# A change to a kernel

A Trainium2 kernel in raw Bass. Each change is traced through the code before it is run; then its result is given, and at the end why.

## The inputs

From the reference program:

~~~python
D_MODEL = 1024
BATCH = 1
SEQ = 512
DEPTH = 1
HEAD_DIM = 64
RWKV_HEADS = 8
RWKV_WIDTH = RWKV_HEADS * HEAD_DIM
DECAY_LORA = 32
AAA_LORA = 32
ATTN_HEADS = 8
ATTN_WIDTH = ATTN_HEADS * HEAD_DIM
MIX_WIDTH = RWKV_WIDTH + ATTN_WIDTH
Q_RANK = 256
KV_RANK = 128
IDX_HEADS = 4
IDX_DIM = 64
TOPK_MAX = 256
Q_BLOCK = 128
NORM_EPS = 1e-6
LN_EPS = 1e-5
GN_EPS = 64e-5
SHIFT_SIZES = [RWKV_WIDTH, RWKV_WIDTH, RWKV_WIDTH, DECAY_LORA, AAA_LORA]
SHIFT_COLS = sum(SHIFT_SIZES)
IN_SIZES = [SHIFT_COLS, RWKV_WIDTH, Q_RANK, KV_RANK, IDX_DIM, IDX_HEADS, ATTN_WIDTH]
IN_COLS = sum(IN_SIZES)
SHIFT_SPLITS = np.cumsum(SHIFT_SIZES)[:-1].tolist()
IN_SPLITS = np.cumsum(IN_SIZES)[:-1].tolist()
D_A = D_MODEL
K_A = 3
D_B = D_MODEL
K_B = 31
N_MEM = 256
N_HEADS = 4
HEAD_DIM_2 = D_MODEL // N_HEADS
D_ATT = N_HEADS * HEAD_DIM_2
N_BRANCH = 3
D_FF = 2816
K_F = 3
EPS = 1e-6
IN_SPLITS_2 = (3 * D_A, 3 * D_A + 2 * D_B, 3 * D_A + 2 * D_B + D_ATT)
_drawn_inputs = setup_inputs
def setup_inputs(seed=0):
    out = dict(first_inputs(seed))
    for name, value in second_inputs(seed + 1).items():
        if name != "x":
            out[name + "_2"] = value
    return out
def setup_inputs(seed=0):
    import zlib
    import numpy as np
    out = dict(_drawn_inputs(seed))
    spreads = {}
    factors = {'k_k': 200.0,
     'gn_b': 5.464,
     'q_norm_g': 4.515,
     'kv_norm_g': 7.221,
     'kidx_g': 4.918,
     'kidx_b': 8.0,
     'norm_mix_g_2': 2.976,
     'norm_mem_g_2': 25.097,
     'b_gate_2': 8.0,
     'conv_b_bias_2': 18.218,
     'ln_b_g_2': 63.256,
     'ln_b_b_2': 64.0,
     'norm_ffn_g_2': 13.893,
     'norm_final_g_2': 22.62,
     'w_up': 2.744,
     'gn_g': 3.164}
    for name, (base, spread) in spreads.items():
        noise = np.random.default_rng([zlib.crc32(name.encode()), seed]).standard_normal(out[name].shape)
        drawn = base * np.exp(spread * noise) if base else spread * noise
        out[name] = __import__('jax').numpy.asarray(drawn.astype(out[name].dtype))
    for name, factor in factors.items():
        out[name] = (out[name] * factor).astype(out[name].dtype)
    return out
~~~

## The kernel

This version passes the check below. Parts that the changes do not touch are left out, as marked.

~~~python
from contextlib import ExitStack
import numpy as np
import concourse.bass as bass
from concourse import mybir
F32 = mybir.dt.float32
F32R = mybir.dt.float32r
ALU = mybir.AluOpType
ACT = mybir.ActivationFunctionType
X_AXIS = mybir.AxisListType.X
P = 128
D = 1024
T = 512
CH = D // P
NT = T // P
HD = 64
NH = 8
NI = NH // 2
# ... lines 18 to 20 left out
FC = FF // P
# ... lines 22 to 29 left out
BLK = 32
# ... lines 31 to 34 left out
    def add(what, i, pieces, nk=CH, k0=0):
# ... lines 36 to 87 left out
_at = 0
for _name, _rows in PARAM_ROWS:
    PARAM_AT[_name] = _at
# ... lines 91 to 96 stand in the diff
def quarter(n):
    return slice(BLK * n, BLK * n + BLK)
def build(nc, dram, out):
# ... lines 100 to 102 left out
    with ctx:
        base = -(-nc.sbuf_base // 32) * 32
        def at(name, offset, shape, dt=F32):
            return nc.alloc_sbuf_tensor_at(name, [P] + shape, dt, offset=base + offset)
        sems = {}
        def sem(name):
            if name not in sems:
                sems[name] = ctx.enter_context(nc.semaphore(name))
            return sems[name]
# ... lines 112 to 117 left out
        ident = at("ident", 114688, [P])
        ones = at("ones", 115200, [P])
        par = at("par", 115712, [PARAM_COLS])
        misc = at("misc", 118272, [128])
        S0 = 118784
# ... lines 123 to 125 left out
        pair_ones = at("pair_ones", S0, [P])
        mask_ar = at("mask_ar", S0 + 512, [2, P])
# ... lines 128 to 135 left out
        gate_a = at("gate_a", R0 + 49152, [NI, T])
        lora = at("lora", R0 + 57344, [T])
        prep = [at(f"prep{j}", R0 + 59392 + 2080 * j, [4 * 129 + 4]) for j in range(4)]
# ... lines 139 to 156 left out
        u_dia = at("u_dia", 98304, [NQ, BLK])
        inv_dia = at("inv_dia", S0 + 1536, [NQ, BLK])
        invT_dia = at("invT_dia", 106496, [NQ, BLK])
        u_blk = at("u_blk", 106496, [BLK, BLK])
        m_blk = at("m_blk", 110592, [BLK, BLK])
# ... lines 162 to 175 left out
        v_tok = at("v_tok", 49152, [NT, T])
        prob_at = [[0, 5120], [10240, 57344]]
# ... lines 178 to 183 stand in the diff
        op2_lo = at("op2_lo", R0 + 16384, [CH, T], F32R)
        mem_tok = at("mem_tok", 16384, [2, D])
# ... lines 186 to 204 left out
        pad_b = [at(f"pad_b{s}", S0 + 2304 * s, [KB - 1 + T]) for s in range(2)]
        conv_f = [[at("conv_f00", S0, [T]), at("conv_f01", S0 + 2048, [T])], [at("conv_f10", S0 + 4096, [T]), tmp[0]]]
# ... lines 207 to 215 left out
        negmax = misc[:, 41:49]
        sums = misc[:, 49:57]
        rsum = misc[:, 57:65]
        mid = misc[:, 81:85]
# ... lines 220 to 238 left out
        def take(eng, key):
            b, n = seq[key]
            eng.wait_ge(full[b], n + 1)
            return ps[b]
        def evac(ins, key):
            ins.then_inc(free[seq[key][0]], 1)
        def evacuated(eng, key):
            b, n = seq[key]
            eng.wait_ge(free[b], n + 1)
# ... lines 248 to 262 left out
        def _(pe):
            turn, ring = [0], list(range(BANKS))
            def bank(key):
                b = ring[turn[0] % len(ring)]
                turn[0] += 1
                assert key not in seq, key
                seq[key] = b, used[b]
                used[b] += 1
                if used[b] > 1:
                    pe.wait_ge(free[b], used[b] - 1)
                return ps[b]
            def done(ins, key):
                ins.then_inc(full[seq[key][0]], 1)
# ... lines 276 to 452 left out
            def decay_and_rate(i):
                b = bank(("z", i))
                done(nc.tensor.matmul(b[:, :], lora[0:32, i * P:i * P + P], tmp[2][0:32, 0:T], start=True, stop=True), ("z", i))
                b = bank(("a", i))
                done(nc.tensor.matmul(b[:, :], lora[32:64, i * P:i * P + P], tmp[2][32:64, 0:T], start=True, stop=True), ("a", i))
            def norms_spread(i):
                b = bank(("kkr", i))
                pe.wait_ge(sem("kk_tok_ready"), 1)
                for c in range(NT):
                    for odd in range(2):
                        n = 2 * NT * i + 2 * c + odd
                        mm = nc.tensor.matmul(b[HD * odd:HD * odd + HD, c * P:c * P + P], kk_tok[:, n:n + 1].to_broadcast([P, HD]),
                                              ident[:, :], start=True, stop=True)
                done(mm, ("kkr", i))
            def key_bonus(i):
                b = bank(("bonus", i))
                pe.wait_ge(sem("rk_ready"), i + 1)
                done(nc.tensor.matmul(b[:, :], pair_ones[:, :], prep[3][:, 0:T], start=True, stop=True), ("bonus", i))
            unit_tiles("ga", 0, oh, ol)
            pe.wait_ge(sem("lora_loaded"), 16)
            decay_and_rate(0)
            norms_spread(0)
            unit_tiles("ga", 1, oh, ol)
            key_bonus(0)
            def head_inputs(p):
                b = bank(("q", p))
                for m in range(2):
                    mm = nc.tensor.matmul(b[:, :], wuq[:, m, p * P:p * P + P], qd[:, m, :], start=m == 0, stop=m == 1)
                done(mm, ("q", p))
                b = bank(("k2", p))
                done(nc.tensor.matmul(b[:, :], wuk[:, p * P:p * P + P], ckv[:, :], start=True, stop=True), ("k2", p))
            def head_values():
                for k in range(NT):
                    b = bank(("vt", k))
                    done(nc.tensor.matmul(b[:, :], ckv[:, k * P:k * P + P], wuv[:, :], start=True, stop=True), ("vt", k))
            def scores(p):
                evacuated(pe, ("q", p))
                evacuated(pe, ("k2", p))
                for j, qs in enumerate(((0, 1), (2,), (3,))):
                    bs = [bank(("s", p, odd, j)) for odd in range(2)]
                    for q in qs:
                        o = slice(SCORE_AT[q][1], SCORE_AT[q][1] + P * (q + 1))
                        for odd in range(2):
                            rows = slice(HD * odd, HD * odd + HD)
                            mm = nc.tensor.matmul(bs[odd][:, o], qT[p % 2][rows, q * P:q * P + P], kT[p % 2][rows, 0:P * (q + 1)],
# ... lines 498 to 517 stand in the diff
                    for k in range(NT):
                        evacuated(pe, ("vt", k))
                for odd, q in TILES:
                    evacuated(pe, ("pT", p, odd, q))
                b = bank(("o", p))
                for k in range(NT):
                    for odd in range(2):
                        h = 2 * p + odd
# ... lines 526 to 531 stand in the diff
                bs = [bank(("U", i, odd)) for odd in range(2)]
                for c in range(NT):
                    for odd in range(2):
# ... lines 535 to 540 left out
                for c in range(NT):
                    for n in range(4):
                        for odd in range(2):
                            rows, ts = slice(HD * odd, HD * odd + HD), slice(c * P + BLK * n, c * P + BLK * n + BLK)
                            mm = nc.tensor.matmul(bs[odd][quarter(n), c * BLK:c * BLK + BLK], bt[rows, i, ts],
# ... lines 546 to 552 left out
            def value_grams(c):
                cs = chunk(c)
                for i2 in range(2):
                    bs = [bank(("gk", c, odd, i2)) for odd in range(2)]
                    for n in range(2):
                        for odd in range(2):
                            i = 2 * i2 + n
                            mm = nc.tensor.matmul(bs[odd][:, n * 256:n * 256 + 256], kt[head_rows(odd), i, cs],
                                                  ar[head_rows(odd), i, :, cs], start=True, stop=True)
                            if n == 1:
                                done(mm, ("gk", c, odd, i2))
# ... lines 564 to 577 left out
            def token_major(c):
                cs = chunk(c)
                for what, src in (("tv", vf), ("tk", kt), ("tb", bt)):
                    if what != "tb" or c < NT - 1:
                        transposes((what, c), [src[:, i, cs] for i in range(NI)])
# ... lines 583 to 591 left out
            def output_gram(c):
                cs = chunk(c)
                bs = [bank(("rb", c, odd)) for odd in range(2)]
                for i in range(NI):
                    for odd in range(2):
                        mm = nc.tensor.matmul(bs[odd][:, i * P:i * P + P], bt[head_rows(odd), i, cs], ar[head_rows(odd), i, 1, cs],
                                              start=True, stop=True)
                        if i == NI - 1:
                            done(mm, ("rb", c, odd))
            def side_products(half):
                bs = [bank((name, half)) for name in ("zA", "zB")]
                for j in range(16):
                    q = 16 * half + j
                    for n, name in ((0, "zA"), (2, "zB")):
                        mm = nc.tensor.matmul(bs[n // 2][quarter(n + 1), BLK * j:BLK * j + BLK], up[quarter(n), q, quarter(n + 1)],
# ... lines 607 to 609 left out
            def side_blocks(half):
# ... lines 611 to 613 left out
                for j in range(16):
                    q, cols = 16 * half + j, slice(BLK * j, BLK * j + BLK)
# ... lines 616 to 624 left out
            def upper_halves(c):
                evacuated(pe, ("mT", c // 2))
                pe.wait_ge(sem("invT_placed"), 2)
                b = bank(("z6", c))
                for h in range(NH):
                    q = NH * c + h
                    mm = nc.tensor.matmul(b[HD:P, HD * h:HD * h + HD], up[0:HD, q, HD:P], invT[0:HD, q, :], start=True, stop=True)
                done(mm, ("z6", c))
            def corners(c):
                evacuated(pe, ("z6", c))
                evacuated(pe, ("mB", c // 2))
                pe.wait_ge(sem("inv_hi_placed"), 2)
                b = bank(("m6", c))
                for h in range(NH):
                    q = NH * c + h
# ... lines 640 to 693 stand in the diff
                    evacuated(pe, ("rb", c, odd))
                b = bank(("yT", c, half))
# ... lines 696 to 930 left out
        def _(sp):
# ... lines 932 to 952 left out
            dw = sem("dsa_w")
# ... lines 954 to 969 left out
        def _(pool):
# ... lines 971 to 975 left out
            nc.gpsimd.memset(ones[:, :], 1.0).then_inc(sem("consts"), 1)
# ... lines 977 to 1000 left out
            def split_lo(u):
# ... lines 1002 to 1005 left out
                nc.gpsimd.tensor_tensor(w_lo[u % 2][:, 0:nk, :], w_raw[u % 2][:, 0:nk, :],
                                        w_hi[u % 2][:, 0:nk, :].bitcast(F32), ALU.subtract).then_inc(lo_ready, 1)
            for u in range(FIRST_POOL_UNIT, first_phase2_unit):
                split_lo(u)
            for i in range(NI):
                e_up = tmp[1][:, 0:516].rearrange("p (c t) -> p c t", c=NT)[:, :, 1:P + 1]
                pool.wait_ge(sem("exps"), 2 * i + 2)
                pool.wait_ge(sem("b_ready"), i + 1)
                nc.gpsimd.tensor_tensor(bt[:, i, :].rearrange("p (c t) -> p c t", c=NT),
                                        prep[1][:, 0:T].rearrange("p (c t) -> p c t", c=NT), e_up, ALU.mult)\
                    .then_inc(sem("bk_decayed"), 1)
                k = kt[:, i, :].rearrange("p (c t) -> p c t", c=NT)
                filled(pool, ("bonus", i))
                nc.gpsimd.tensor_tensor(k, k, e_up, ALU.mult).then_inc(sem("bk_decayed"), 1)
# ... lines 1020 to 1039 left out
        def _(act):
# ... lines 1041 to 1065 left out
            for c in range(CH):
# ... lines 1067 to 1071 left out
                A(raw_hi[:, c, :], x_res[:, c, :], ACT.Copy, scale=gain[:, c:c + 1]).then_inc(sem("x0_hi"), 1)
# ... lines 1073 to 1090 left out
            for m in range(2):
                evacuated(act, ("qd", 0, m))
                A(prep[m][:, 0:T], qd[:, m, :], ACT.Square).then_inc(sem("sq_q"), 1)
            hi_chunks((2, 3), "xn")
            evacuated(act, ("kvi", 0, 0))
            A(prep[2][:, 0:T], ckv[:, :], ACT.Square).then_inc(sem("sq_kv"), 1)
# ... lines 1097 to 1102 left out
            A(tmp[2][:, 0:T], prep[3][:, 0:T], ACT.Copy, scale=omm[:, 12:13]).then_inc(sem("unshifted"), 1)
# ... lines 1104 to 1106 left out
            A(prep[3][:, 0:T], kidx[:, :], ACT.Square).then_inc(sem("ki_sq"), 1)
# ... lines 1108 to 1112 left out
            def unshifted(key, dst, col):
                A(dst, take(act, key)[:, :], ACT.Copy, scale=omm[:, col:col + 1]).then_inc(sem("unshifted"), 1)
# ... lines 1115 to 1124 left out
            for half in range(2):
# ... lines 1126 to 1140 left out
                for i in (2 * half, 2 * half + 1):
                    evacuated(act, ("k", half, i - 2 * half))
                    A(kk_sq[:, i, :], kt[:, i, :], ACT.Square, scale=pcol("k_k", i)).then_inc(sem("kk_sq"), 1)
# ... lines 1144 to 1150 left out
            def decay_and_rate(i):
                if i:
                    act.wait_ge(sem("prep_ready"), i)
                    act.wait_ge(sem("bk_decayed"), 2 * i)
                evac(A(prep[0][:, 0:T], take(act, ("z", i))[:, :], ACT.Tanh, scale=0.5, bias=half_wa[:, i:i + 1]), ("z", i))
                evac(A(prep[1][:, 0:T], take(act, ("a", i))[:, :], ACT.Tanh, scale=0.5, bias=half_wa[:, NI + i:NI + i + 1]), ("a", i))
                evacuated(act, ("a", i))
                A(rs[:, :], prep[1][:, 0:T], ACT.Identity, scale=half_ka[:, i:i + 1], bias=omka[:, i:i + 1]).then_inc(sem("rate_ready"), 1)
            def decays(i):
                act.wait_ge(sem("cum_ready"), i + 1)
                A(tmp[0][:, 0:516], prep[2][:, 0:516], ACT.Exp, scale=-0.5 * KAPPA).then_inc(sem("exps"), 1)
                A(tmp[1][:, 0:516], prep[2][:, 0:516], ACT.Exp, scale=0.5 * KAPPA).then_inc(sem("exps"), 1)
            evac(A(kk_tok[:, :], take(act, "kk")[:, 0:NI * 2 * NT], ACT.Sqrt, scale=4.0), "kk")
            for half in range(2):
# ... lines 1165 to 1170 left out
                if half == 0:
                    act.wait_ge(sem("relu_used"), 12)
                    decay_and_rate(0)
                    decays(0)
            def head_inputs(p):
                evac(A(qT[p % 2][:, :], take(act, ("q", p))[:, :], ACT.Copy, scale=HD ** -0.5), ("q", p))
                evac(A(kT[p % 2][:, :], take(act, ("k2", p))[:, :], ACT.Copy), ("k2", p))
            def head_values():
                for k in range(NT):
                    evac(A(v_tok[:, k, :], take(act, ("vt", k))[:, :], ACT.Copy), ("vt", k))
            def exps(p):
# ... lines 1182 to 1193 stand in the diff
                    evac(A(probT[odd][:, 0:q + 1, q * P:q * P + P], b, ACT.Copy), ("pT", p, odd, q))
            def strict_upper(i):
                for odd in range(2):
                    b = take(act, ("U", i, odd))
                    evac(A(up[:, NI * odd + i::NH, :], b[:, :].rearrange("p (c t) -> p c t", c=NT), ACT.Copy), ("U", i, odd))
# ... lines 1199 to 1222 stand in the diff
                b = take(act, ("yv", c, i2))[:, 0:256].rearrange("p (i t) -> p i t", i=2)
                evac(A(y_scan[:, 2 * i2:2 * i2 + 2, c * P:c * P + P], b, ACT.Copy), ("yv", c, i2))
            def token_major(c):
                if c >= 2:
                    filled(act, ("yv", c - 2, 1))
                evac(A(tok_v[c % 2][:, :], take(act, ("tv", c))[:, :], ACT.Copy), ("tv", c))
                evac(A(tok_k[c % 2][:, :], take(act, ("tk", c))[:, :], ACT.Copy), ("tk", c))
                if c < NT - 1:
                    evac(A(tok_b[:, c, :], take(act, ("tb", c))[:, :], ACT.Copy), ("tb", c))
            def key_values(c):
                b = take(act, ("pv", c))[:, 0:256].rearrange("p (i d) -> p i d", i=NI)
                evac(A(p_v[:, c, :, :], b, ACT.Copy), ("pv", c))
            def corners(c):
# ... lines 1236 to 1254 stand in the diff
            for half in range(2):
# ... lines 1256 to 1265 stand in the diff
            for t in range(2):
                A(sq_mem[:, :], mem_tok[:, t, :], ACT.Square, accum_out=rs_mem[:, t:t + 1]).then_inc(sem("mem_sq"), 1)
# ... lines 1268 to 1270 left out
            for t in range(2):
                A(mem_tok[:, t, :], mem_tok[:, t, :], ACT.Copy, scale=rs_mem[:, t:t + 1]).then_inc(sem("mem_scaled"), 1)
# ... lines 1273 to 1281 left out
            for k in range(CH):
                b = take(act, ("memT", k - k % 2))[:, MEM * (k % 2):MEM * (k % 2) + MEM]
                A(memn_hi[:, k, :], b, ACT.Copy, scale=pcol("norm_mem_g_2", k)).then_inc(sem("memn_hi"), 1)
# ... lines 1285 to 1293 left out
            for i in range(NI):
                A(op_hi[:, NI + i, :], gate_a[:, i, :], ACT.Copy).then_inc(sem("mix_hi"), 1)
# ... lines 1296 to 1316 left out
            for i in range(4):
                filled(act, ("wout", i, 1))
                after_unit()
                for c in (2 * i, 2 * i + 1):
                    evacuated(act, ("wout", i, c % 2))
                    A(sq2[:, c, :], x_res[:, c, :], ACT.Square).then_inc(sem("sq_y"), 1)
                    A(sq_g[:, c, :], x_res[:, c, :], ACT.Square, scale=pcol("final_g", c)).then_inc(sem("sq_yg"), 1)
# ... lines 1324 to 1340 left out
            def mem_exp(h):
                for qt in range(NT):
# ... lines 1343 to 1346 left out
                    evac(A(prob2[qt][:, :], b[:, 0:MEM], ACT.Exp, scale=1.0 / 16, bias=negmax[:, qt:qt + 1],
                           accum_out=sums[:, qt:qt + 1]), ("s2", h, qt))
            def gate(branch, i, before):
                for m in range(2):
                    if before is not None:
                        evacuated(act, ("y", *before, m))
                    evac(A(gates[m][:, :], take(act, ("pg", branch, i, m))[:, :], ACT.Sigmoid,
                           bias=pcol("b_gate_2", 8 * branch + 2 * i + m)), ("pg", branch, i, m))
# ... lines 1355 to 1387 left out
            def ln_sigmoids(first, last):
                for c in range(first, last):
                    act.wait_ge(sem("ln_scaled"), c + 1)
                    A(tmp[1][:, 0:T], tmp[0][:, 0:T], ACT.Sigmoid, bias=pcol("ln_b_b_2", c)).then_inc(sem("ln_sig"), 1)
# ... lines 1392 to 1414 left out
            for i in range(FC):
                for m in range(2):
                    if i >= 2:
                        act.wait_ge(sem("act_ready"), i - 1)
                    A(conv_f[i % 2][m][:, 0:T], take(act, ("up", i, m))[:, :], ACT.Copy,
                      scale=pcol("conv_ffn_w_2", 4 * FC + FC * m + i)).then_inc(sem("tap_ready"), 1)
# ... lines 1421 to 1431 left out
            for c in range(2):
                A(x_res[:, c, :], x_res[:, c, :], ACT.Copy, scale=pcol("norm_final_g_2", c)).then_inc(sem("fin_gained"), 1)
            A(rs[:, :], take(act, "rs_fin2")[:, :], ACT.Copy).then_inc(sem("rs_fin_copied"), 1)
        @block.vector
        def _(dve):
            V = nc.vector
            steps = [0]
            def link(ins):
                steps[0] += 1
                ins.then_inc(sem("dve_steps"), 1)
                dve.wait_ge(sem("dve_steps"), steps[0])
            split = [0]
            def split_lo(upto):
                while split[0] <= min(upto, FIRST_POOL_UNIT - 1):
# ... lines 1446 to 1452 left out
                    V.tensor_tensor(w_lo[u % 2][:, 0:nk, 0:n], w_raw[u % 2][:, 0:nk, 0:n],
                                    w_hi[u % 2][:, 0:nk, 0:n].bitcast(F32), ALU.subtract).then_inc(lo_ready, 1)
            roots = [0]
            def variance(key, width, scale, eps):
# ... lines 1457 to 1459 left out
                V.reciprocal(rs[:, 0:width], rs[:, 0:width]).then_inc(sem("var_ready"), 1)
                roots[0] += 1
                dve.wait_ge(sem("rs_ready"), roots[0])
            def parts(src, hi, lo, name):
                link(V.tensor_copy(hi, src))
                V.tensor_tensor(lo, src, hi.bitcast(F32), ALU.subtract).then_inc(sem(name), 1)
# ... lines 1466 to 1469 left out
            def scaled_chunk(gain, c, r, name):
                ins = V.scalar_tensor_tensor(tmp[c % 2][:, 0:T], x_res[:, c, :], pcol(gain, c), r[:, :], ALU.mult, ALU.mult)
# ... lines 1472 to 1482 left out
            def input_sum(first, last):
                for c in range(first, last):
                    dve.wait_ge(sem("sq_x"), c + 1)
                    ins = V.tensor_tensor(sq_x[:, 0, :], sq_x[:, 0, :], sq_x[:, c, :], ALU.add)
# ... lines 1487 to 1490 left out
            for c in range(CH):
# ... lines 1492 to 1495 left out
                V.scalar_tensor_tensor(raw_lo[:, c, :], x_res[:, c, :], gain[:, c:c + 1], raw_hi[:, c, :].bitcast(F32), ALU.mult,
                                       ALU.subtract).then_inc(sem("x0_lo"), 1)
# ... lines 1498 to 1518 left out
            def token_root(key, t, scale, eps, name):
                evac(V.tensor_scalar(t, take(dve, key)[:, 0:NT], scale, eps, ALU.mult, ALU.add), key)
                evacuated(dve, key)
                V.reciprocal(t, t).then_inc(sem(name + "_var"), 1)
# ... lines 1523 to 1541 left out
            V.tensor_tensor(prep[3][:, 0:T], take(dve, ("wa", 0, 0))[:, :], rs[:, :], ALU.mult).then_inc(sem("wa_scaled"), 1)
# ... lines 1543 to 1557 left out
            for m in range(2):
                evacuated(dve, ("qd", 0, m))
                ins = V.scalar_tensor_tensor(qd[:, m, :], qd[:, m, :], pcol("q_norm_g", m), b[:, :], ALU.mult, ALU.mult)
# ... lines 1561 to 1579 left out
            def index_scores(qt):
                w = P * (qt + 1)
                s = score[:, qt, 0:w]
                for h in range(4):
# ... lines 1584 to 1586 left out
                    if h:
                        ins = V.scalar_tensor_tensor(s, r, wi, s, ALU.mult, ALU.add)
# ... lines 1589 to 1596 left out
            def topk_rounds(upto):
                per_tile = TOPK // 8
                while rounds[0] < upto:
# ... lines 1600 to 1604 left out
                    link(V.max(top8, s))
                    link(V.match_replace(s, top8, s, TAKEN))
                    if n == per_tile - 1:
                        link(V.tensor_scalar(s, s, -2.0e38, MASKED, ALU.is_gt, ALU.mult))
            u = 3
            for half in range(2):
                for w, dst in enumerate((lambda i: ar[:, i, 1, :], lambda i: kt[:, i, :], lambda i: vf[:, i, :])):
# ... lines 1612 to 1638 left out
            cum = prep[2][:, 0:516].rearrange("p (c t) -> p c t", c=NT)
            e_down = tmp[0][:, 0:516].rearrange("p (c t) -> p c t", c=NT)
            e_up = tmp[1][:, 0:516].rearrange("p (c t) -> p c t", c=NT)
            def chunked(t):
# ... lines 1643 to 1656 stand in the diff
                evac(V.scalar_tensor_tensor(prep[0][:, 0:T], kt[:, i, :], pcol("k_k", i), b[:, :], ALU.mult, ALU.mult), ("kkr", i))
                evacuated(dve, ("kkr", i))
                link(V.tensor_tensor(kt[:, i, :], kt[:, i, :], rs[:, :], ALU.mult))
                V.scalar_tensor_tensor(prep[3][:, 0:T], ar[:, i, 1, :], pcol("r_k", i), kt[:, i, :], ALU.mult, ALU.mult)\
                    .then_inc(sem("rk_ready"), 1)
                V.scalar_tensor_tensor(prep[1][:, 0:T], prep[1][:, 0:T], 1.0, prep[0][:, 0:T], ALU.add, ALU.mult).then_inc(sem("b_ready"), 1)
            def decayed(i):
                dve.wait_ge(sem("exps"), 2 * i + 2)
                V.tensor_tensor(dec.rearrange("p (i c) -> p i c", i=NI)[:, i, 0:NT - 1], e_up[:, 1:NT, 0], e_down[:, 0:NT - 1, P],
                                ALU.mult)
                V.scalar_tensor_tensor(chunked(ar[:, i, 0, :]), chunked(prep[0][:, 0:T]), -2.0, e_down[:, :, 0:P], ALU.mult, ALU.mult)
                b = take(dve, ("bonus", i))
                evac(V.tensor_tensor(bonus_v[:, i, :], b[:, :], vf[:, i, :], ALU.mult), ("bonus", i))
                dve.wait_ge(sem("rk_ready"), i + 1)
                V.tensor_tensor(chunked(ar[:, i, 1, :]), chunked(ar[:, i, 1, :]), e_down[:, :, 1:P + 1], ALU.mult).then_inc(sem("prep_ready"), 1)
            evacuated(dve, "kk")
            link(V.tensor_scalar(kk_tok[:, :], kk_tok[:, :], 2e-12, None, ALU.max))
            V.reciprocal(kk_tok[:, :], kk_tok[:, :]).then_inc(sem("kk_tok_ready"), 1)
            for half in range(2):
                for m in range(2):
                    b = take(dve, ("ga", half, m))
                    dve.wait_ge(sem("sig_g"), 4 + 2 * half + m + 1)
                    evac(V.tensor_tensor(gate_a[:, 2 * half + m, :], b[:, :], sig_t[m][:, :], ALU.mult), ("ga", half, m))
                u += 1
                split_lo(min(u + 1, first_phase2_unit - 1))
                if half == 0:
                    topk_rounds(48)
                    for m in range(2):
                        for n in range(2):
# ... lines 1686 to 1692 stand in the diff
                    evacuated(dve, ("ga", half, m))
            decayed(0)
            def maxima(p):
                for n, (odd, q) in enumerate(TILES):
# ... lines 1697 to 1699 left out
                        dve.wait_ge(sem("causal"), 1)
                    j, at = SCORE_AT[q]
# ... lines 1702 to 1714 stand in the diff
                for i in range(NI):
                    for odd in range(2):
# ... lines 1717 to 1721 left out
            def substitution(first, last):
                for s in range(first, last):
                    w = BLK - 1 - s
                    pr = prod[:, 0:(s + 1) * w].rearrange("p (r t) -> p r t", t=w)
                    m = m_blk[:, 0:s + 1, s + 1:BLK]
                    link(V.tensor_tensor(pr, m_blk[:, 0:s + 1, s:s + 1].to_broadcast([P, s + 1, w]),
                                         u_blk[:, s:s + 1, s + 1:BLK].to_broadcast([P, s + 1, w]), ALU.mult))
                    link(V.tensor_tensor(m, m, pr, ALU.add))
# ... lines 1730 to 1733 left out
            def value_grams(c, i2):
                if c:
                    filled(dve, ("yv", c - 1, i2))
                for odd in range(2):
                    h = NI * odd + 2 * i2
                    b = take(dve, ("gk", c, odd, i2))[:, :].rearrange("p (n a t) -> p n a t", n=2, a=2)
                    evac(V.tensor_tensor(g_k[:, h:h + 2, :, :], b, mask_ar[:, :, :].unsqueeze(1).to_broadcast([P, 2, 2, P]),
                                         ALU.mult), ("gk", c, odd, i2))
            def corner_parts(half):
                qs = slice(16 * half, 16 * half + 16)
                for name, n in (("mA", 0), ("mB", 2)):
                    b = take(dve, (name, half))[quarter(n), :].rearrange("p (q t) -> p q t", t=BLK)
                    evac(V.tensor_copy(inv[quarter(n), qs, quarter(n + 1)], b), (name, half))
            def output_gram(c):
                for odd in range(2):
                    b = take(dve, ("rb", c, odd))[:, :].rearrange("p (i t) -> p i t", i=NI)
                    evac(V.tensor_tensor(g_b[:, c, NI * odd:NI * odd + NI, :], b,
                                         mask_ar[:, 1:2, :].to_broadcast([P, NI, P]), ALU.mult), ("rb", c, odd))
            def upper_halves(c):
                if c >= 2:
                    filled(dve, ("m6", c - 2))
                evac(V.tensor_copy(z6[c % 2][HD:P, :], take(dve, ("z6", c))[HD:P, :]), ("z6", c))
# ... lines 1756 to 1803 stand in the diff
            roots[0] += 1
            def scan_out(c, half):
# ... lines 1806 to 1808 left out
            for c in range(NT):
# ... lines 1810 to 1817 left out
                if c < NT - 1:
# ... lines 1819 to 1823 left out
                    ins = V.tensor_tensor(state[(c + 1) % 2][:, :, :], b, f.unsqueeze(2).to_broadcast([P, NI, HD]), ALU.mult)
# ... lines 1825 to 1827 left out
            for k in range(CH):
                b = take(dve, ("memT", k - k % 2))[:, MEM * (k % 2):MEM * (k % 2) + MEM]
                dve.wait_ge(sem("memn_hi"), k - k % 2 + 2)
                ins = V.scalar_tensor_tensor(memn_lo[:, k, :], b, pcol("norm_mem_g_2", k), memn_hi[:, k, :].bitcast(F32),
                                             ALU.mult, ALU.subtract)
# ... lines 1833 to 1836 left out
            def rwkv_lo(i):
                dve.wait_ge(sem("mix_hi"), NI + i + 1)
                V.tensor_tensor(op_lo[:, i, :], gate_r[:, i, :], op_hi[:, i, :].bitcast(F32), ALU.subtract)\
# ... lines 1840 to 1846 left out
            V.reciprocal(gn_tok[:, :], gn_tok[:, :]).then_inc(sem("gn_tok_var"), 1)
            for i in range(NI):
                evacuated(dve, ("o", i))
            for i in range(NI):
                dve.wait_ge(sem("mix_hi"), i + 1)
                V.tensor_tensor(op_lo[:, NI + i, :], gate_a[:, i, :], op_hi[:, NI + i, :].bitcast(F32), ALU.subtract)\
# ... lines 1853 to 1872 left out
            def sum_squares(key, sq, i):
                dve.wait_ge(sem("sq_" + key), 2 * i + 2)
                for c in (2 * i, 2 * i + 1):
                    if c:
                        ins = V.tensor_tensor(sq[:, 0, :], sq[:, 0, :], sq[:, c, :], ALU.add)
# ... lines 1878 to 1902 left out
            V.reciprocal(tok_mix, tok_mix).then_inc(sem("tok_mix_var"), 1)
# ... lines 1904 to 1908 left out
            def mix_norm(c):
                ins = V.scalar_tensor_tensor(tmp[c % 2][:, 0:T], x_res[:, c, :], both_g[:, c:c + 1], r_mix[:, :], ALU.mult, ALU.mult)
# ... lines 1911 to 1927 left out
            def conv_taps(n):
                for _ in range(n):
# ... lines 1930 to 1941 left out
                    else:
                        to = conv_b[:, i, :] if k == KB - 1 else y
                        ins = V.scalar_tensor_tensor(to, pad[:, k:k + T], pcol("conv_b_w_2", 8 * k + i), y, ALU.mult, ALU.add)
# ... lines 1945 to 1956 left out
            def mem_softmax(h):
                for n in range(NT + 1):
                    if n < NT:
                        b = take(dve, ("s2", h, n))
                        link(V.tensor_reduce(negmax[:, n:n + 1], b[:, 0:MEM], X_AXIS, ALU.max, negate=True))
                        V.tensor_scalar(negmax[:, n:n + 1], negmax[:, n:n + 1], 1.0 / 16, None, ALU.mult).then_inc(sem("max2_ready"), 1)
                    if n:
# ... lines 1964 to 1966 left out
                        V.tensor_scalar(prob2[q][:, :], prob2[q][:, :], rsum[:, q:q + 1], None, ALU.mult).then_inc(sem("prob2_ready"), 1)
# ... lines 1968 to 1971 left out
            def mem_out(h):
                for d in range(2):
# ... lines 1974 to 1976 left out
                    ins = V.tensor_tensor(op2_lo[:, 2 * h + d, :], b[:, :], hi.bitcast(F32), ALU.subtract)
# ... lines 1978 to 1998 left out
            def gate_steps(branch):
                for i in range(4):
# ... lines 2001 to 2025 left out
                    if branch == 0 and i == 1:
                        b = take(dve, "ln_mean")
                        for c in range(CH):
                            ins = V.scalar_tensor_tensor(conv_b[:, c, :], b[:, :], -1.0 / D, conv_b[:, c, :], ALU.mult, ALU.add)
# ... lines 2030 to 2082 left out
            for i in range(FC):
                for m in range(2):
                    b, y = take(dve, ("up", i, m)), conv_f[i % 2][m]
                    dve.wait_ge(sem("tap_ready"), 2 * i + m + 1)
                    for back in (1, 2):
                        w = pcol("conv_ffn_w_2", 2 * FC * (2 - back) + FC * m + i)
                        ins = V.scalar_tensor_tensor(y[:, back:T], b[:, 0:T - back], w, y[:, back:T], ALU.mult, ALU.add)
# ... lines 2090 to 2114 left out
        at = PARAM_AT[name]
# ... lines 2116 to 2130 left out
        for at, w, col, n, k0 in pieces:
# ... lines 2132 to 2159 left out
~~~

## The check

Each version is built for the chip and then run in the instruction-level simulator with its race detector on. The run must end, and the outputs must be finite and agree with the reference within bounds. A version can fail by a data race, a semaphore race, a deadlock, NaN or inf, wrong values, a read of memory that it has not written, or a refusal by the build. The simulator fills memory that was never written with NaN and refuses most reads of bytes that still belong to an earlier tile. The race detector takes semaphore waits and drains, with what follows from them, as order. Queue order serves between TensorE's matmuls and transposes, except in the row-tile case below; on another engine it does not order a compute instruction's write after an earlier compute instruction's read, whatever the distance. It also counts as data races, when nothing orders them, two engines on one PSUM bank and 32-partition quadrant, reads included; two matmuls from different row tiles of one tiling mode into one bank and quadrant; and two Pool instructions in which different Q7 cores both read or both write the same 16 partitions, the cores being counted from each operand's start partition. A wait on an engine's compute instruction covers its earlier compute instructions. Most reads of SBUF or PSUM bytes last written under another tensor's name are refused, padding included.

## Change 1, to the kernel above

~~~diff
--- before.py
+++ after.py
@@ -91,6 +91,7 @@
     _at += _rows
 PARAM_COLS = -(-_at // P) * P
 TILES = [(odd, q) for qs in ((0, 1), (2,), (3,)) for odd in range(2) for q in qs]
+MASS_ORDER = [(odd, q) for q in range(NT) for odd in range(2)]
 SCORE_AT = [(0, 0), (0, P), (1, 0), (2, 0)]
 FIRST_POOL_UNIT = 9
 MIX_ORDER = [*range(NI, CH), *range(NI)]
@@ -178,6 +179,10 @@
         prob = [[[at(f"prob{s}_{odd}_{q}", prob_at[s][odd] + 256 * q * (q + 1), [P * (q + 1)]) for q in range(NT)] for odd in range(2)]
                 for s in range(2)]
         probT = [at(f"probT{odd}", 16384 + 8192 * odd, [NT, T]) for odd in range(2)]
+        soft = at("soft", S0 + 5632, [48])
+        peak = [soft[:, 8 * s:8 * s + 8] for s in range(2)]
+        mass = [soft[:, 16 + 8 * s:24 + 8 * s] for s in range(2)]
+        inv_mass = [soft[:, 32 + 8 * s:40 + 8 * s] for s in range(2)]
         gn_tok = at("gn_tok", R0, [NI * 2 * NT])
         sq_gn = at("sq_gn", R0 + 57344, [NI, T])
         op2_hi = at("op2_hi", R0, [CH, T], F32R)
@@ -498,20 +503,9 @@
                                                   start=True, stop=True)
                             if q == qs[-1]:
                                 done(mm, ("s", p, odd, j))
-            def attention_start():
-                decay_and_rate(1)
-                norms_spread(1)
-                pe.wait_ge(sem("dsa_w"), 16 * 3)
-                evacuated(pe, "rs_kv")
-                head_inputs(0)
-                strict_upper(0)
-                head_values()
-                scores(0)
-                head_inputs(1)
-                key_bonus(1)
             def probabilities_turned(p):
                 for n, (odd, q) in enumerate(TILES):
-                    pe.wait_ge(sem("prob_ready"), 2 * NT * p + n + 1)
+                    pe.wait_ge(sem("exp_ready"), 2 * NT * p + n + 1)
                     transposes(("pT", p, odd, q), [prob[p % 2][odd][q][:, k * P:k * P + P] for k in range(q + 1)])
             def heads_out(p):
                 if p == 0:
@@ -526,6 +520,13 @@
                         mm = nc.tensor.matmul(b[HD * odd:HD * odd + HD, k * P:T], v_tok[:, k, h * HD:h * HD + HD],
                                               probT[odd][:, k, k * P:T], start=k == 0, stop=k == NT - 1)
                 done(mm, ("o", p))
+                b = bank(("mass", p))
+                pe.wait_ge(sem("mass_inverted"), p + 1)
+                for odd, q in MASS_ORDER:
+                    n = TILES.index((odd, q))
+                    mm = nc.tensor.matmul(b[HD * odd:HD * odd + HD, q * P:q * P + P], inv_mass[p % 2][:, n:n + 1].to_broadcast([P, HD]),
+                                          ident[:, :], start=True, stop=True)
+                done(mm, ("mass", p))
             def strict_upper(i):
                 pe.wait_ge(sem("prep_ready"), i + 1)
                 pe.wait_ge(sem("bk_decayed"), 2 * i + 1)
@@ -640,54 +641,71 @@
                     mm = nc.tensor.matmul(b[0:HD, HD * h:HD * h + HD], z6[c % 2][HD:P, HD * h:HD * h + HD], inv[HD:P, q, HD:P],
                                           start=True, stop=True)
                 done(mm, ("m6", c))
-            attention_start()
-            for p in range(NI - 1):
-                scores(p + 1)
-                strict_upper(p + 1)
-                if p + 2 < NI:
-                    decay_and_rate(p + 2)
-                    norms_spread(p + 2)
-                probabilities_turned(p)
-                if p + 2 < NI:
-                    head_inputs(p + 2)
-                else:
-                    pe.wait_ge(sem("prep_ready"), NI)
-                    pe.wait_ge(sem("bk_decayed"), 2 * NI)
-                    token_major(0)
-                    value_grams(0)
-                heads_out(p)
-                if p + 2 < NI:
-                    key_bonus(p + 2)
-            def chunk_values(c, between=None):
+            pe.wait_ge(sem("dsa_w"), 16 * 3)
+            evacuated(pe, "rs_kv")
+            head_inputs(0)
+            decay_and_rate(1)
+            norms_spread(1)
+            scores(0)
+            strict_upper(0)
+            head_values()
+            key_bonus(1)
+            for p in range(1, NI):
+                head_inputs(p)
+                scores(p)
+                if p + 1 < NI:
+                    decay_and_rate(p + 1)
+                    norms_spread(p + 1)
+                strict_upper(p)
+                if p + 1 < NI:
+                    probabilities_turned(p - 1)
+                    heads_out(p - 1)
+                    key_bonus(p + 1)
+            def chunk_values(c, before_second=None):
                 evacuated(pe, ("tv", c))
                 value_products(c, 0)
+                if before_second is not None:
+                    before_second()
                 if c < NT - 1:
                     key_values(c)
-                if between is not None:
-                    between()
                 value_products(c, 1)
+            pe.wait_ge(sem("prep_ready"), NI)
+            pe.wait_ge(sem("bk_decayed"), 2 * NI)
+            token_major(0)
+            probabilities_turned(NI - 2)
+            value_grams(0)
+            heads_out(NI - 2)
             chunk_values(0)
             probabilities_turned(NI - 1)
             token_major(1)
             value_grams(1)
             heads_out(NI - 1)
-            for c in range(1, NT):
-                chunk_values(c)
-                if c + 1 < NT:
-                    token_major(c + 1)
-                    value_grams(c + 1)
+            chunk_values(1)
             pe.wait_ge(sem("blocks_out"), 2)
             side_products(0)
             side_products(1)
+            token_major(2)
+            value_grams(2)
             side_blocks(0)
             side_blocks(1)
-            for c in (0, 2):
-                upper_halves(c)
-                upper_halves(c + 1)
-                output_gram(c)
-                corners(c)
-                corners(c + 1)
-                output_gram(c + 1)
+            def first_halves():
+                token_major(3)
+                upper_halves(0)
+                upper_halves(1)
+            chunk_values(2, first_halves)
+            value_grams(3)
+            corners(0)
+            corners(1)
+            def second_halves():
+                upper_halves(2)
+                upper_halves(3)
+                output_gram(0)
+            chunk_values(3, second_halves)
+            output_gram(1)
+            corners(2)
+            corners(3)
+            output_gram(2)
+            output_gram(3)
             def scan_out(c, half):
                 cs = chunk(c)
                 for odd in range(2):
@@ -1182,12 +1200,8 @@
                 for n, (odd, q) in enumerate(TILES):
                     evacuated(act, ("s", p, odd, SCORE_AT[q][0]))
                     t = prob[p % 2][odd][q][:, :]
-                    A(t, t, ACT.Exp, bias=negmax[:, n:n + 1], scale=-1.0, accum_out=sums[:, n:n + 1]).then_inc(sem("exp_ready"), 1)
-            def probabilities(p):
-                act.wait_ge(sem("sums_inverted"), p + 1)
-                for n, (odd, q) in enumerate(TILES):
-                    t = prob[p % 2][odd][q][:, :]
-                    A(t, t, ACT.Copy, scale=rsum[:, n:n + 1]).then_inc(sem("prob_ready"), 1)
+                    A(t, t, ACT.Exp, bias=peak[p % 2][:, n:n + 1], scale=-1.0, accum_out=mass[p % 2][:, n:n + 1])\
+                        .then_inc(sem("exp_ready"), 1)
             def turned(p):
                 for odd, q in TILES:
                     b = take(act, ("pT", p, odd, q))[:, 0:P * (q + 1)].rearrange("p (k t) -> p k t", t=P)
@@ -1199,24 +1213,21 @@
                 for odd in range(2):
                     b = take(act, ("D", i, odd))[:, 0:P].rearrange("p (c t) -> p c t", c=NT)
                     evac(A(u_dia[:, NI * odd + i::NH, :], b, ACT.Copy), ("D", i, odd))
+            head_inputs(0)
             decay_and_rate(1)
-            head_inputs(0)
             strict_upper(0)
             decays(1)
             head_values()
             exps(0)
-            head_inputs(1)
-            probabilities(0)
-            for p in range(NI - 1):
-                exps(p + 1)
-                strict_upper(p + 1)
-                if p + 2 < NI:
-                    decay_and_rate(p + 2)
-                turned(p)
-                if p + 2 < NI:
-                    decays(p + 2)
-                    head_inputs(p + 2)
-                    probabilities(p + 1)
+            for p in range(1, NI):
+                head_inputs(p)
+                if p + 1 < NI:
+                    decay_and_rate(p + 1)
+                strict_upper(p)
+                if p + 1 < NI:
+                    turned(p - 1)
+                    decays(p + 1)
+                    exps(p)
             def value_products(c, i2):
                 b = take(act, ("xv", c, i2))[:, 0:256].rearrange("p (o n) -> p o n", o=2)
                 evac(A(x_v[:, c, :].rearrange("p (o n) -> p o n", o=2)[:, :, P * i2:P * i2 + P], b, ACT.Copy), ("xv", c, i2))
@@ -1236,19 +1247,22 @@
                 b = take(act, ("m6", c))[0:HD, :].rearrange("p (q t) -> p q t", t=HD)
                 evac(A(inv[0:HD, NH * c:NH * c + NH, HD:P], b, ACT.Copy), ("m6", c))
             token_major(0)
-            probabilities(NI - 1)
-            def chunk_values(c):
+            turned(NI - 2)
+            exps(NI - 1)
+            def chunk_values(c, before_second=None):
                 value_products(c, 0)
+                if before_second is not None:
+                    before_second()
                 if c < NT - 1:
                     key_values(c)
                 value_products(c, 1)
             chunk_values(0)
             turned(NI - 1)
-            for c in range(1, NT):
-                token_major(c)
-                chunk_values(c)
+            token_major(1)
+            chunk_values(1)
             for half in range(2):
                 evac(A(z5[quarter(1), half, :], take(act, ("zA", half))[quarter(1), :], ACT.Copy), ("zA", half))
+            token_major(2)
             act.wait_ge(sem("zeroed"), 2)
             for n in range(2):
                 A(invT[quarter(n), :, quarter(n)], invT_dia[quarter(n), :, :], ACT.Copy).then_inc(sem("invT_placed"), 1)
@@ -1256,10 +1270,12 @@
                 qs = slice(16 * half, 16 * half + 16)
                 b = take(act, ("mT", half))[quarter(1), :].rearrange("p (q t) -> p q t", t=BLK)
                 evac(A(invT[quarter(1), qs, quarter(0)], b, ACT.Copy), ("mT", half))
+            chunk_values(2, lambda: token_major(3))
             corners(0)
             corners(1)
             for n in range(2):
                 A(inv[quarter(n), :, quarter(n)], inv_dia[quarter(n), :, :], ACT.Copy).then_inc(sem("inv_lo_placed"), 1)
+            chunk_values(3)
             corners(2)
             corners(3)
             act.wait_ge(sem("mem_loaded"), 16)
@@ -1643,14 +1659,13 @@
                 return t.rearrange("p (c t) -> p c t", c=NT)
             def key_terms(i):
                 evacuated(dve, ("z", i))
-                if i:
-                    link(V.memset(cum[:, :, 0:1], 0.0))
+                running = prep[3][:, 0:T + 1]
+                link(V.memset(running[:, 0:1], 0.0))
+                link(V.tensor_tensor_scan(running[:, 1:T + 1], ones[:, 0:1].to_broadcast([P, T]), prep[0][:, 0:T], 0.0, ALU.add, ALU.add))
                 for c in range(NT):
-                    ins = V.tensor_tensor_scan(cum[:, c, 1:P + 1], ones[:, :], prep[0][:, c * P:c * P + P], 0.0, ALU.add, ALU.add)
-                    link(ins)
-                link(V.tensor_copy(mid, cum[:, :, HD]))
-                V.tensor_tensor(cum, cum, mid.unsqueeze(2).to_broadcast([P, NT, P + 1]), ALU.subtract)\
-                    .then_inc(sem("cum_ready"), 1)
+                    span = running[:, c * P:c * P + P + 1]
+                    ins = V.tensor_scalar(cum[:, c, :], span, running[:, c * P + HD:c * P + HD + 1], None, ALU.subtract)
+                ins.then_inc(sem("cum_ready"), 1)
                 evacuated(dve, ("a", i))
                 dve.wait_ge(sem("rate_ready"), i + 1)
                 b = take(dve, ("kkr", i))
@@ -1686,7 +1701,6 @@
                             evacuated(dve, ("r", m, n))
                             evacuated(dve, ("k", m, n))
                             evacuated(dve, ("v", m, n))
-                    link(V.memset(prep[2][:, 0:516], 0.0))
                     key_terms(0)
             for half in range(2):
                 for m in range(2):
@@ -1702,13 +1716,16 @@
                     w = P * (q + 1)
                     b = take(dve, ("s", p, odd, j))
                     ins = V.tensor_tensor_reduce(prob[p % 2][odd][q][:, :], b[:, at:at + w], score[:, q, 0:w], -1.0, 3.0e38, ALU.add,
-                                                 ALU.min, accum_out=negmax[:, n:n + 1])
+                                                 ALU.min, accum_out=peak[p % 2][:, n:n + 1])
                     if q:
                         evac(ins, ("s", p, odd, j))
             def probs(p):
                 dve.wait_ge(sem("exp_ready"), 2 * NT * (p + 1))
-                V.reciprocal(rsum[:, :], sums[:, :]).then_inc(sem("sums_inverted"), 1)
+                V.reciprocal(inv_mass[p % 2], mass[p % 2]).then_inc(sem("mass_inverted"), 1)
             def heads_out(i):
+                b = take(dve, ("mass", i))
+                evac(V.tensor_tensor(gate_a[:, i, :], b[:, :], gate_a[:, i, :], ALU.mult), ("mass", i))
+                evacuated(dve, ("mass", i))
                 b = take(dve, ("o", i))
                 evac(V.tensor_tensor(gate_a[:, i, :], b[:, :], gate_a[:, i, :], ALU.mult), ("o", i))
             def blocks_in():
@@ -1756,48 +1773,46 @@
             key_terms(1)
             maxima(0)
             decayed(1)
-            probs(0)
-            for p in range(NI - 2):
-                maxima(p + 1)
-                if p:
-                    heads_out(p - 1)
-                key_terms(p + 2)
-                probs(p + 1)
-                decayed(p + 2)
+            for p in range(1, NI - 1):
+                if p >= 2:
+                    heads_out(p - 2)
+                maxima(p)
+                probs(p - 1)
+                key_terms(p + 1)
+                decayed(p + 1)
+            heads_out(NI - 3)
             maxima(NI - 1)
-            heads_out(NI - 3)
+            probs(NI - 2)
             blocks_in()
-            substitution(0, 4)
+            substitution(0, 8)
             probs(NI - 1)
-            substitution(4, 10)
             value_grams(0, 0)
             value_grams(0, 1)
             heads_out(NI - 2)
-            substitution(10, 14)
+            substitution(8, 16)
             value_grams(1, 0)
             value_grams(1, 1)
             heads_out(NI - 1)
-            substitution(14, 20)
-            value_grams(2, 0)
-            value_grams(2, 1)
-            substitution(20, 26)
-            value_grams(3, 0)
-            value_grams(3, 1)
-            substitution(26, BLK - 1)
+            substitution(16, BLK - 1)
             blocks_out()
             for half in range(2):
                 evac(V.tensor_copy(z5[quarter(3), half, :], take(dve, ("zB", half))[quarter(3), :]), ("zB", half))
+            value_grams(2, 0)
+            value_grams(2, 1)
             dve.wait_ge(sem("blocks_out"), 2)
             dve.wait_ge(sem("zeroed"), 2)
             for n in (2, 3):
                 V.tensor_copy(inv[quarter(n), :, quarter(n)], inv_dia[quarter(n), :, :]).then_inc(sem("inv_hi_placed"), 1)
             corner_parts(0)
             corner_parts(1)
-            for c in (0, 2):
-                upper_halves(c)
-                upper_halves(c + 1)
+            upper_halves(0)
+            upper_halves(1)
+            value_grams(3, 0)
+            value_grams(3, 1)
+            upper_halves(2)
+            upper_halves(3)
+            for c in range(NT):
                 output_gram(c)
-                output_gram(c + 1)
             dve.wait_ge(sem("mem_sq"), 2)
             link(V.tensor_scalar(rs_mem, rs_mem, 1.0 / D, EPS2, ALU.mult, ALU.add))
             V.reciprocal(rs_mem, rs_mem).then_inc(sem("var_ready"), 1)
~~~

### Trace

1. Hunks in order.
 - `MASS_ORDER` added.
 - `soft` (48 fp32 at S0+5632) is split into `peak`, `mass` and `inv_mass`, two slots of 8 columns each.
 - PE: `attention_start` goes, `pT` waits on `exp_ready`, and each pair gets a `("mass", p)` bank.
 - PE: the main loop and the tail are reordered, with callbacks inside `chunk_values`.
 - ACT: the `probabilities` pass goes, exp uses `peak`/`mass`, and the order changes.
 - DVE `key_terms`: one 512-long scan in `prep[3]`, then four subtractions into `cum`; the `prep[2]` memset goes.
 - DVE: `probs` and `heads_out` are altered and the order changes.

2. Space for `soft`. `inv_dia` starts at S0+1536. The column slices give NQ = 8·4 = 32, so it takes 32·32·4 = 4096 bytes and ends at S0+5632, where `soft` begins. `soft` ends at S0+5824. `conv_f10` covers S0+4096 to S0+6144, but belongs to the late FFN. Columns 0–15, 16–31 and 32–47 are disjoint. R0 and some tiles are left out, so no printed overlap appears.

3. Does the new scan compute the same thing? The old one restarted per chunk, and the middle was subtracted. The new one has `running[0]=0` and `running[t]` = sum of (1+tanh). For c=3 the span is columns 384..512, 129 wide, and the middle is column 448. Any offset common to a chunk cancels. The sum reaches at most 1024, where an fp32 step is about 6e-5, so relative drift after the exp factor is around 1e-4 or less. `prep[3]` has 520 columns and 513 are used. The four writes cover all 516 columns of `cum`, so losing the memset leaves nothing unwritten.

4. Races on `prep[3]`. The memset and the scan are both `link`ed before the scalar pointer is read. The later write `V.scalar_tensor_tensor(prep[3]...` follows the `tensor_scalar` reads; between them stand `evacuated(dve, ("kkr", i))` and a `link`, whose increments come from later DVE instructions. The PE bonus matmul of i-1 reads `prep[3]`, and `take(dve, ("bonus", i))` in `decayed(i-1)` precedes `key_terms(i)`. ACT's reads of `prep[2]` for i-1 are covered by `dve.wait_ge(sem("exps"), 2 * i + 2)`. For i=0, earlier users fed the index path; its waits are partly left out.

5. Are `peak` and `mass` reused too soon? `maxima(2)` rewrites `peak[0]` after `probs(0)`, which waited for `exp_ready` 8. `maxima(3)` follows `probs(1)`, which waited for 16. `exps(2)` writes `mass[0]` only after `evacuated` on the s banks of pair 2, DVE instructions later than reciprocal 0. `probs(2)` rewrites `inv_mass[0]` after `heads_out(0)` took `("mass", 0)`. `probs(3)` follows `heads_out(1)`. All five close.

6. `prob` buffers: `maxima(2)` overwrites `prob[0]`, read by the pair 0 transposes. `heads_out(0)` comes before it and takes mass 0, which PE issues after those transposes; the Trainium skill's TensorE page says matmuls complete in program order. `maxima(3)` has `heads_out(1)` the same way. `probT` is rewritten by `turned(1)` after `take` of a pT1 transpose, issued after o0.

7. Removed `prob_ready` wait: the transposes now wait `exp_ready` 8p+n+1, an increment on the exp itself in the same TILES order. Removed `sums_inverted`: no printed user remains. Misc `negmax`/`sums`/`rsum` are still written by the later memory softmax before use.

8. The mass matmul: lhsT `[P,1]` broadcast to 64 columns, rhs identity, so out[m,t] = inv_mass[t]. Column n comes from `TILES.index`, as in exps. Each region uses start=True and never accumulates, so bit clearing does no harm. The 8 regions fill both halves of 512 columns. On DVE the in-place product with `gate_a` is followed by `evacuated(dve, ("mass", i))` before the second product. Scaling after the value sum is algebraically equal; every exp is at most 1 and the mass is positive.

9. Deadlock, first trips, taking eight banks (BANKS is left out). PE issues q0,k20,z1,a1,kkr1,s0×6,U0,D0,vt×4,bonus1. ACT drains q0,k20,z1,a1,U0,D0,vt, then `exps(0)`. DVE drains kkr1,s0,bonus1. Each queue follows PE's order. For p=1, ACT's z2 waits `prep_ready` 2, given by `decayed(1)` before `maxima(1)`. mass0 needs `probs(0)`, reached after `maxima(1)`. bonus2 needs `rk_ready` 3 from `key_terms(2)`. DVE takes bonus2 before o0/mass0, but only banks eight later wait on those, so nothing closes.

10. Middle and last trips. s2's fourth bank waits for o0, freed by `heads_out(0)` before `maxima(2)`. At p=3, ACT takes q3,k23,U3,D3, then tv0,tk0,tb0, pT2, then `exps(3)`. `probs(3)` on DVE precedes gk0, and its exp needs pT2, which PE issues before gk0. mass2 needs `probs(2)`, mass3 `probs(3)`; both stand ahead.

11. The tail. PE: zA/zB, tv2.., gk2, side blocks, xv/yv(2,0), token 3, z6 0 and 1, pv2, the rest of chunk 2, gk3, m6 0 and 1, chunk 3 with z6 2, 3 and rb0 inside, rb1, m6 2 and 3, rb2, rb3. DVE: zB, gk2, corner parts, z6 0 and 1, gk3, z6 2 and 3, rb0–3. The wait on m6 0 in `upper_halves(2)` is satisfied, as m6 0 is issued first. gk3 waits yv(2,·), issued earlier. ACT matches: token 3 between the halves of chunk 2, corners 0 and 1 before chunk 3. Pool's condition for `zeroed` is in left-out lines.

12. ACT's `head_inputs(0)` now runs ahead of `act.wait_ge(sem("prep_ready"), i)`, so `qT[0]`/`kT[0]` may be written while DVE finishes gating. Does this hit bytes that DVE reads? Their addresses are left out. The same holds for `z5`, `z6`, `g_b` and the inverse tiles, written before chunks 2 and 3 finish. Nothing printed shows a collision.

13. Weighing: no printed fault stands. The riskiest new access is the double-buffered `inv_mass`/`mass`, closed by `b = take(dve, ("mass", i))` and the `exp_ready` wait. What remains is unseen aliasing under the moved writes, or an unseen Pool wait. The forecast is that the version will pass.

Verdict before the run: it passes the check (chance of passing: 71 in 100).

### Result

The version passed the check. It also gave the right result on a Trainium2 chip.

## Why change 1 passed

A near version deadlocked:

~~~text
DeadlockException: Deadlock detected!
simulate(): machine quiescent with 27 timeline(s) still parked — deadlock:
  core 0 I-10701: parked on SemWait { wait: SyncWait { sync_type: semaphore, id: 100, ant_name: Some("bank_full0"), wait_mode: sem_ge_imm, wait_value: Some(14), wait_reg: None }, receive_overhead_ns: 7 }
  core 0 I-1238: parked on SemWait { wait: SyncWait { sync_type: semaphore, id: 109, ant_name: Some("bank_free1"), wait_mode: sem_ge_imm, wait_value: Some(13), wait_reg: None }, receive_overhead_ns: 29 }
[cut]
~~~

From that version to this one:

~~~diff
--- before.py
+++ after.py
@@ -1775,13 +1775,13 @@
             decayed(1)
             for p in range(1, NI - 1):
+                if p >= 2:
+                    heads_out(p - 2)
                 maxima(p)
                 probs(p - 1)
-                if p >= 2:
-                    heads_out(p - 2)
                 key_terms(p + 1)
                 decayed(p + 1)
+            heads_out(NI - 3)
             maxima(NI - 1)
             probs(NI - 2)
-            heads_out(NI - 3)
             blocks_in()
             substitution(0, 8)
~~~

The tightest place is the eight-bank PSUM ring around pair 2. PE issues `("o", 0)`, `("mass", 0)`, `("bonus", 2)`, `("q", 2)`, `("k2", 2)`, then the six score banks. Counting eight banks from o0, the fourth score bank, `("s", 2, 1, 1)`, reuses o0's bank, so `pe.wait_ge(free[b], used[b] - 1)` needs o0 evacuated. Only DVE's `heads_out(0)` does that, and this version calls it before `maxima(2)`.

The near version called `maxima(p)` first. The code gives the rule: a consumer must not wait for a bank that PE can issue only after that same consumer's later evacuation. `scores` takes both banks of a j before any of its matmuls. PE would hold the bank of `("s", 2, 0, 1)` and stop at the next one, while DVE waits for the held bank to fill. The message fits: one party waits for `bank_full0` at 14 and another for `bank_free1` at 13, adjacent banks of the ring. It names no engine or key, so the pair is likely DVE in `maxima(2)` and PE in `scores(2)`.

The same count holds for pair 3, where `heads_out(NI - 3)` now stands before `maxima(NI - 1)`; that stall was not run separately. `mass` itself is ready, since `probs(0)` runs one trip earlier.

The trace in hindsight. Step 10 decided it: "s2's fourth bank waits for o0, freed by `heads_out(0)` before `maxima(2)`", and the recount of o0, mass0, bonus2, q2, k22 and three score banks gives eight. Its closing weighing named `inv_mass`/`mass` as riskiest, while the near run points to that bank order. Step 9 assumed eight banks, since the value of BANKS is left out. Step 3's drift of "around 1e-4 or less" was an estimate, with KAPPA not printed; the result shows only that the error stays within the bound. Steps 4, 11 and 12 left open the earlier users of `prep[3]`, Pool's `zeroed` and the addresses under the moved ACT writes; the simulator pass settles these for the checker. The chip gave the right result in its own run.

To carry over. When a change adds a bank per trip to a shared PSUM ring or reorders its consumers, count one full ring forward from each long-held bank. Check that its evacuation stands, on the consumer's queue, before any wait for a bank that PE fills at or after the reuse, a bank already held but not yet filled included.
